# A change to a kernel

A Trainium2 kernel in raw Bass. Each change is traced through the code before it is run; then its result is given, and at the end why.

## The inputs

From the reference program:

~~~python
D_MODEL = 1024
BATCH = 1
SEQ = 256
DEPTH = 2
N_HEADS_MLA = 8
MLA_QK_NOPE = 64
MLA_QK_ROPE = 32
MLA_V = 64
MLA_Q_RANK = 768
MLA_KV_RANK = 256
MLA_QK = MLA_QK_NOPE + MLA_QK_ROPE
N_HEADS_SB = 8
SB_HEAD = 64
N_HEADS_MOBA = 8
MOBA_HEAD = 64
MOBA_BLOCK = 256
MOBA_TOPK = 3
MOBA_Q_CHUNK = 32
Q_BLOCK = 128
ROPE_THETA = 500000.0
PARTIAL_ROPE_DIM = MOBA_HEAD // 4
D_FF = 4 * D_MODEL
N_BRANCH = 3
EPS = 1e-6
NEG_INF = -1e30
W_MLA = N_HEADS_MLA * MLA_V
W_SB = N_HEADS_SB * SB_HEAD
W_MOBA = N_HEADS_MOBA * MOBA_HEAD
IN_SPLITS = (MLA_Q_RANK, MLA_KV_RANK, MLA_QK_ROPE, 3 * W_SB, 3 * W_MOBA, N_BRANCH * D_MODEL)
D_IN = sum(IN_SPLITS)
SPLIT_POINTS = [int(v) for v in np.cumsum(IN_SPLITS)[:-1]]
GRID_W = 64
CTX_LEN = 256
D_MIX = D_MODEL
W_F = D_MIX // 4
W_ATT = D_MIX // 4
W_CONV = D_MIX // 4
W_POOL = D_MIX // 4
HEAD_DIM = 64
N_HEADS = W_ATT // HEAD_DIM
N_KV_HEADS = N_HEADS // 2
GQA = N_HEADS // N_KV_HEADS
KV_DIM = N_KV_HEADS * HEAD_DIM
F_HEADS = 4
def setup_inputs(seed=0):
    out = dict(first_inputs(seed))
    for name, value in second_inputs(seed + 1).items():
        if name != "x":
            out[name + "_2"] = value
    return out
def setup_inputs(seed=0):
    import zlib
    import numpy as np
    out = dict(_drawn_inputs(seed))
    spreads = {}
    factors = {'norm1_g': 4.847,
     'q_norm_g': 8.0,
     'kv_norm_g': 8.0,
     'final_norm_g': 2.745,
     'ctx_2': 6.793,
     'b_mod_2': 2.819,
     'q_gain_2': 28.794,
     'k_gain_2': 29.594,
     'conv_b_2': 43.37,
     'pool_scale_2': 4.818}
    for name, (base, spread) in spreads.items():
        noise = np.random.default_rng([zlib.crc32(name.encode()), seed]).standard_normal(out[name].shape)
        drawn = base * np.exp(spread * noise) if base else spread * noise
        out[name] = __import__('jax').numpy.asarray(drawn.astype(out[name].dtype))
    for name, factor in factors.items():
        out[name] = (out[name] * factor).astype(out[name].dtype)
    return out
~~~

## The kernel

This version passes the check below. Parts that the changes do not touch are left out, as marked.

~~~python
from contextlib import ExitStack
import numpy as np
import concourse.bass as bass
from concourse import mybir
F32 = mybir.dt.float32
F32R = mybir.dt.float32r
BF16 = mybir.dt.bfloat16
I32 = mybir.dt.int32
ACT = mybir.ActivationFunctionType
ALU = mybir.AluOpType
AX_X = mybir.AxisListType.X
P = 128
D = 1024
KT = D // P
S = 256
TT = S // P
DEPTH = 2
# ... lines 18 to 22 left out
CW = 256
RAW = 5
SPLIT = 2
# ... lines 26 to 32 left out
MLA_SCALE = 1.0 / float(np.sqrt(QK))
HEAD_SCALE = 1.0 / 8.0
SBQ, SBK, SBV, QL, CKV, KPE = 0, 2, 4, 6, 9, 10
MBQ, MBK, MBV, UQ, UKV = 11, 13, 15, 17, 21
GB, WSB, GC, WMB, GA, WMLA, WOUT, FF = 22, 26, 28, 32, 34, 38, 40, 44
FF_ORDER = [("up", 0), ("up", 1), ("down", 0), ("up", 2), ("down", 1), ("up", 3), ("down", 2), ("down", 3)]
FF_STEPS = [(kind, q, c) for kind, q in FF_ORDER for c in range(4)]
N_CHUNKS = FF + len(FF_STEPS)
# ... lines 41 to 52 stand in the diff
    return WSB <= j < GC or WMB <= j < GA or WMLA <= j < WOUT
# ... lines 54 to 64 left out
K_IDENT, K_ONES, K_TRI, K_BLK, K_PAST, K_NEG = (i * P for i in range(6))
# ... lines 66 to 92 left out
class Links:
    def __init__(self, engine, sem):
        self.engine, self.sem, self.n = engine, sem, 0
    def __call__(self, instruction):
        self.n += 1
        instruction.then_inc(self.sem, 1)
        self.engine.wait_ge(self.sem, self.n)
class Memory:
    def __init__(self, nc, stack, tag):
        self.nc, self.stack, self.tag, self.sems = nc, stack, tag, []
    def sb(self, name, shape, dt=F32):
        return self.stack.enter_context(self.nc.sbuf_tensor(f"{self.tag}_{name}", shape, dt))
    def bank(self, name):
        return self.stack.enter_context(self.nc.psum_tensor(f"{self.tag}_{name}", [P, 512], F32))
    def sem(self, name):
        s = self.stack.enter_context(self.nc.semaphore(f"{self.tag}_{name}"))
        self.sems.append(s)
        return s
# ... lines 111 to 116 left out
def start_program(nc, a, keep):
# ... lines 118 to 126 stand in the diff
        turn = m.sb("turn", [P, 2, S])
        half = m.sb("half", [P, 2, S])
        banks = [m.bank(f"turn{i}") for i in range(4)]
        pos_ps = m.bank("pos")
        c_ps = m.bank("c")
        const_in, x_in, c_in, pos_in = (m.sem(n) for n in ("const_in", "x_in", "c_in", "pos_in"))
        pos_ready, pos_spread, turned, x_copied, c_turned = (
            m.sem(n) for n in ("pos_ready", "pos_spread", "turned", "x_copied", "c_turned"))
        c_expd, ang_ready, sin_ready, bf_ready, dve_link = (
            m.sem(n) for n in ("c_expd", "ang_ready", "sin_ready", "bf_ready", "dve_link"))
# ... lines 137 to 139 left out
        with nc.Block() as block:
            @block.sync
# ... lines 142 to 148 stand in the diff
                pe.wait_ge(const_in, 16)
                pe.wait_ge(x_in, 16)
                ident = k[:, K_IDENT:K_IDENT + P]
                for t in range(KT):
                    for tt in range(TT):
                        last = pe.transpose(banks[t // 2 % 4][:, (t % 2) * S + tt * P:(t % 2) * S + tt * P + P],
# ... lines 155 to 162 stand in the diff
            @block.scalar
            def _(act):
                act.wait_ge(const_in, 16)
# ... lines 166 to 172 stand in the diff
                                   ACT.Copy).then_inc(x_copied, 1)
# ... lines 174 to 177 left out
            def _(dve):
                link = Links(dve, dve_link)
                dve.wait_ge(pos_in, 16)
                dve.tensor_copy(pos_f[:], pos_i[:]).then_inc(pos_ready, 1)
# ... lines 182 to 188 stand in the diff
                link(dve.tensor_scalar(ang[:, 1, :], pos_ps[:, 0:S], col(COL_INV_MB), None, ALU.mult))
# ... lines 190 to 202 left out
def first_layers(nc, a, keep):
    with ExitStack() as stack:
        m = Memory(nc, stack, "first")
        raw = [m.sb(f"raw{i}", [P, SLOT]) for i in range(RAW)]
        w_hi = [m.sb(f"w_hi{i}", [P, SLOT], F32R) for i in range(SPLIT)]
        w_lo = [m.sb(f"w_lo{i}", [P, SLOT], F32R) for i in range(SPLIT)]
# ... lines 209 to 243 left out
# ... lines 244 to 253 stand in the diff
# ... lines 254 to 256 left out
# ... lines 257 to 268 stand in the diff
        rope_swapped, rope_cos, rope_done, kpe_spread = (
            m.sem(n) for n in ("rope_swapped", "rope_cos", "rope_done", "kpe_spread"))
# ... lines 271 to 273 left out
        arg_ready, arg_exp, prob_t_ready, o_hi_made, o_ready = (
            m.sem(n) for n in ("arg_ready", "arg_exp", "prob_t_ready", "o_hi_made", "o_ready"))
        gate_ready, merge_added, merged_hi, merged_ready = (
# ... lines 277 to 283 stand in the diff
        eps_col = k[:, K_COL + COL_EPS:K_COL + COL_EPS + 1]
# ... lines 285 to 287 left out
# ... lines 288 to 295 stand in the diff
# ... lines 296 to 329 left out
# ... lines 330 to 335 stand in the diff
            return [(n, s) for s in (2, 1, 0) for n, at in enumerate(PAIR_STEP) if at + s == j]
# ... lines 337 to 349 left out
        with nc.Fori(0, DEPTH) as layer:
            with nc.Block() as block:
                @block.sync
# ... lines 353 to 370 stand in the diff
# ... lines 371 to 375 left out
                def _(pe):
                    def product(out, wh, wl, xh, xl, nk, start=True, stop=True, first=None):
                        for t in range(nk):
# ... lines 379 to 382 left out
# ... lines 383 to 404 stand in the diff
                            last = pe.matmul(ssq, ones, sq[:, t, :], start=t == 0, stop=t == KT - 1)
# ... lines 406 to 492 left out
                    def chunk(j):
# ... lines 494 to 534 left out
                        else:
                            first = None
                            if j in (0, FF):
                                first = lambda t: (h_ready, 8 * (j == FF) + t + 1)
# ... lines 539 to 549 stand in the diff
                        for n, stage in pair_stage(j):
                            (scores, second_products, values)[stage](n)
                        if j == LAT_STEP[0]:
# ... lines 553 to 560 stand in the diff
                    link = Links(act, act_link)
# ... lines 562 to 568 left out
                    def squares(norm):
                        for t in range(0, KT, 2):
                            if norm == NORM2:
                                wait_evacuated(act, RING[WOUT + t // 2])
# ... lines 573 to 580 stand in the diff
                            act.activation(h_hi[:, t, :], full[:, t, :], ACT.Copy).then_inc(h_hi_made, 1)
# ... lines 582 to 668 left out
                    for j in range(N_CHUNKS):
# ... lines 670 to 682 left out
                        if WMLA <= j < WOUT:
                            for e in range(2):
                                t = 4 * (j - WMLA) + 2 * e
                                act.wait_ge(merge_added, 4 + 2 * (j - WMLA) + e + 1)
                                act.activation(h_hi[:, t:t + 2, :], merged[:, t:t + 2, :], ACT.Copy).then_inc(
# ... lines 688 to 694 stand in the diff
                            pool.wait_ge(rope_swapped, rope_no[j] + 1)
                            pool.tensor_tensor(t, t, table(kind, 0, lo, hi, n), ALU.mult).then_inc(rope_cos, 1)
# ... lines 697 to 709 left out
                        if j in UP_NO:
                            n = UP_NO[j]
                            if n >= 2:
                                pool.wait_ge(ff_ready, n - 1)
                            wait_evacuated(pool, RING[j])
                            pool.tensor_tensor(relu_sq[n % 2], relu[n % 2], relu[n % 2], ALU.mult).then_inc(relu_sqd, 1)
                @block.vector
                def _(dve):
                    link = Links(dve, dve_link)
                    def split(j):
                        dve.wait_ge(hi_made, j + 1)
                        nk, ncol = shape_of(j)
                        dve.tensor_tensor(w_lo[j % SPLIT][:, 0:nk * ncol], raw[place["chunk", j] % RAW][:, 0:nk * ncol],
# ... lines 723 to 734 stand in the diff
                        dve.wait_ge(ssq_used, norm + 1)
# ... lines 736 to 740 left out
                    def spread(t, n):
                        return t[:].rearrange("p (a t) -> p a t", a=1).broadcast_to([P, n, S])
# ... lines 743 to 748 stand in the diff
# ... lines 749 to 854 left out
                    def residual(t, bank, gate_at):
                        for c in range(2):
                            last = dve.scalar_tensor_tensor(
                                out=keep.x[:, t + c, :], in0=bank[:, c * S:(c + 1) * S],
# ... lines 859 to 864 stand in the diff
                    split(1)
                    for j in range(N_CHUNKS):
# ... lines 867 to 873 left out
                        if j == WOUT:
# ... lines 875 to 880 stand in the diff
                        if WMLA <= j < WOUT:
                            for e in range(2):
                                t = 4 * (j - WMLA) + 2 * e
# ... lines 884 to 888 left out
W2 = P
RAW2 = 5
NAMES2 = ["q", "q", "k", "v", "za", "za", "uf", "uf", "zf", "zf", "cb", "cb", "cc", "cc", "ch", "ch", "zc", "zc",
          "up", "up", "zp", "zp"]
# ... lines 893 to 901 stand in the diff
# ... lines 902 to 905 left out
    at = np.where((i[:, None] % HD) < 32, n[None, :] // GRID_W, n[None, :] % GRID_W).astype(np.float32)
# ... lines 907 to 915 left out
        rows = slice(tt * P, (tt + 1) * P)
# ... lines 917 to 919 left out
        lo = np.clip(n - width // 2, 0, S)
        hi = np.clip(n + width - width // 2, 0, S)
# ... lines 922 to 926 left out
def second_start(nc, a, keep, keep2):
# ... lines 928 to 941 stand in the diff
        ident = k[:, K_IDENT:K_IDENT + P]
        eps_col = k[:, K_COL + COL_EPS:K_COL + COL_EPS + 1]
# ... lines 944 to 952 stand in the diff
            @block.tensor
            def _(pe):
                for t in range(KT):
                    if t % 4 == 0:
# ... lines 957 to 965 stand in the diff
# ... lines 966 to 970 left out
            def _(act):
# ... lines 972 to 976 left out
# ... lines 977 to 985 stand in the diff
                                   ACT.Copy).then_inc(copied, 1)
            @block.vector
            def _(dve):
# ... lines 989 to 991 left out
                dve.wait_ge(cols_ready, 1)
# ... lines 993 to 1003 stand in the diff
    link(dve.scalar_tensor_tensor(out=var, in0=var, scalar=-0.5, in1=rstd, op0=ALU.mult, op1=ALU.mult))
    link(dve.tensor_tensor(var, var, rstd, ALU.mult))
    link(dve.scalar_tensor_tensor(out=rstd, in0=var, scalar=1.5, in1=rstd, op0=ALU.add, op1=ALU.mult))
def second_layer(nc, a, keep, keep2, l):
# ... lines 1008 to 1010 left out
    with ExitStack() as stack:
        m = Memory(nc, stack, f"second{l}")
        raw = [m.sb(f"raw{i}", [P, KT, W2]) for i in range(RAW2)]
        w_hi = [m.sb(f"w_hi{i}", [P, KT, W2], F32R) for i in range(SPLIT)]
        w_lo = [m.sb(f"w_lo{i}", [P, KT, W2], F32R) for i in range(SPLIT)]
# ... lines 1016 to 1037 left out
        var, guess, rstd = prob_t[0], prob_t[1], m.sb("rstd", [P, 512])
        nmax, psums, rsum = m.sb("nmax", [P, 2]), m.sb("psums", [P, 2]), m.sb("rsum", [P, 2])
# ... lines 1040 to 1058 stand in the diff
        qk_swapped = m.sem("qk_swapped")
# ... lines 1060 to 1064 left out
        act_link, dve_link = m.sem("act_link"), m.sem("dve_link")
        k = keep.consts
        k2 = keep2.consts
        ident, ones, blk = (k[:, c:c + P] for c in (K_IDENT, K_ONES, K_BLK))
        eps_col = k[:, K_COL + COL_EPS:K_COL + COL_EPS + 1]
# ... lines 1070 to 1075 left out
        step_no = {s: n for n, s in enumerate(steps)}
        chunks = [j for kind, j in steps if kind == "w"]
        chunk_no = {j: n for n, j in enumerate(chunks)}
        done_at = {j: step_no["w", j] + 1 for j in chunks}
        jobs = [(s, h) for s in range(SEQ2) for h in range(4)]
        job_step = [10 + 2 * n for n in range(len(jobs))] if ctx_out else [10 + 3 * n for n in range(len(jobs))]
# ... lines 1082 to 1097 stand in the diff
            return 2 * S if NAMES2[j] == "k" else T
# ... lines 1099 to 1116 left out
            return silu[name][:, j, 0:T], slice(0, P), first + j, slice(0, T)
# ... lines 1118 to 1125 stand in the diff
                    sp.dma_start(rows[at:at + n, :], src).then_inc(rows_in, 16)
# ... lines 1127 to 1148 stand in the diff
                        for g in range(4):
# ... lines 1150 to 1153 left out
            def _(pe):
                def product(out, wh, wl, xh, xl, order):
                    for n, t in enumerate(order):
                        pe.matmul(out, wh(t), xh(t), start=n == 0, stop=False, skip_group_check=True)
                        pe.matmul(out, wh(t), xl(t), start=False, stop=False, skip_group_check=True)
# ... lines 1159 to 1181 stand in the diff
                    wait_evacuated(pe, i)
                    pe.wait_ge(ssq_used, 2 + i)
# ... lines 1184 to 1219 left out
                def unit(n):
# ... lines 1221 to 1277 left out
                    else:
                        for f in range(2):
                            wait_evacuated(pe, step_no["fourier_seq", f])
                        for f in range(2):
# ... lines 1282 to 1292 stand in the diff
                    for i, stage in job_stages(n):
# ... lines 1294 to 1311 stand in the diff
                    act.activation(rstd[:, 0:w], guess[:, 0:w], ACT.Exp, scale=-0.5).then_inc(rstd_guess, 1)
# ... lines 1313 to 1406 left out
# ... lines 1407 to 1415 stand in the diff
                    dve.tensor_scalar(var[:, 0:w], misc[:, 0:w], 1.0 / dim, EPS, ALU.mult, ALU.add).then_inc(ssq_used, 1)
                    dve.wait_ge(ssq_used, norm + 1)
                    v_, r_ = var[:, 0:w], rstd[:, 0:w]
# ... lines 1419 to 1434 stand in the diff
# ... lines 1435 to 1545 left out
# ... lines 1546 to 1552 stand in the diff
                        split(0)
                        split(1)
                for n in range(len(steps)):
                    for i, stage in job_stages(n):
                        if stage == 0:
                            after_scores(i)
                        elif stage == 2:
# ... lines 1560 to 1567 stand in the diff
        clear(nc, m.sems)
class Keep2:
# ... lines 1570 to 1582 stand in the diff
# ... lines 1583 to 1585 left out
        turned, copied, stored = m.sem("turned"), m.sem("copied"), m.sem("stored")
# ... lines 1587 to 1610 left out
        keep = Keep(Memory(nc, stack, "keep"))
# ... lines 1612 to 1644 left out
~~~

## The check

Each version is built for the chip and then run in the instruction-level simulator with its race detector on. The run must end, and the outputs must be finite and agree with the reference within bounds. A version can fail by a data race, a semaphore race, a deadlock, NaN or inf, wrong values, a read of memory that it has not written, or a refusal by the build. The simulator fills memory that was never written with NaN and refuses most reads of bytes that still belong to an earlier tile.

## Change 1, to the kernel above

~~~diff
--- before.py
+++ after.py
@@ -41,12 +41,17 @@
 PAIR_STEP = [6, 8, 10, 12, 17, 19, 21, 23, 25, 27, 29, 31]
 SB, MB, MLA = range(3)
 ADA_FIRST = 8
-ADA_STEP = {0: 8, 1: 9, 2: 10, 3: 11, 4: 12, 5: 13, 15: 14, 16: 15, 34: 16, 35: 17, 36: 18, 37: 19,
-            45: 20, 46: 21, 47: 22, 48: 23}
+SUM_STEP = {("ada", g): j for g, j in zip(range(8, 24), (0, 2, 4, 6, 8, 21, 24, 27, 28, 31, 32, 33, 47, 51, 55, 59))}
+SUM_STEP.update({("mod2", g): j for g, j in zip(range(12), (1, 5, 9, 22, 25, 29, 45, 49, 53, 57, 61, 65))})
+SUM_ORDER = [("ada", g) for g in range(ADA_FIRST)] + sorted(SUM_STEP, key=SUM_STEP.get)
+SUMS = [(item, v) for item in SUM_ORDER for v in ((0,) if item[0] == "ada" else (1, 2))]
+SUM_LAG = 3
+SUM_SLOTS = 3
+N_MOD2 = 24
 LAT_STEP = (12, 14)
 SPREAD_STEP = 16
-R_ADA, R_N1, R_N2, R_QN, R_KVN = 0, 48, 56, 64, 70
-N_ROWS = 72
+R_ADA, R_N1, R_N2, R_QN, R_KVN, R_MOD2 = 0, 48, 56, 64, 70, 72
+N_ROWS = R_MOD2 + N_MOD2
 def is_down(j):
     return j >= FF and FF_STEPS[j - FF][0] == "down"
 def is_out(j):
@@ -118,9 +123,9 @@
     with ExitStack() as stack:
         m = Memory(nc, stack, "start")
         x_tok = m.sb("x_tok", [P, TT, D])
-        c_rows = m.sb("c_rows", [KT, P])
-        c_exp = m.sb("c_exp", [P, KT])
-        c_col = m.sb("c_col", [P, KT])
+        c_rows = m.sb("c_rows", [3 * KT, P])
+        c_exp = m.sb("c_exp", [P, 3 * KT])
+        c_col = m.sb("c_col", [P, 3 * KT])
         pos_i = m.sb("pos_i", [1, S], I32)
         pos_f = m.sb("pos_f", [1, S])
         ang = m.sb("ang", [P, 2, S])
@@ -142,7 +147,8 @@
             def _(sp):
                 sp.dma_start(k[:], a["consts1"]).then_inc(const_in, 16)
                 sp.dma_start(x_tok[:], a["x"].rearrange("b (t p) d -> p (b t) d", p=P)).then_inc(x_in, 16)
-                sp.dma_start(c_rows[:], a["c"].rearrange("b (k p) -> (b k) p", p=P)).then_inc(c_in, 16)
+                for v, src in enumerate((a["c"][0], a["c_2"][0], a["c_ctx_2"])):
+                    sp.dma_start(c_rows[v * KT:(v + 1) * KT, :], src.rearrange("(k p) -> k p", p=P)).then_inc(c_in, 16)
                 sp.dma_start(pos_i[:], a["positions"]).then_inc(pos_in, 16)
             @block.tensor
             def _(pe):
@@ -155,8 +161,8 @@
                                             x_tok[:, tt, t * P:(t + 1) * P], ident)
                     if t % 2:
                         last.then_inc(turned, 1)
-                pe.wait_ge(c_in, 16)
-                pe.transpose(c_ps[:, 0:KT], c_rows[:], k[0:KT, K_IDENT:K_IDENT + KT]).then_inc(c_turned, 1)
+                pe.wait_ge(c_in, 48)
+                pe.transpose(c_ps[:, 0:3 * KT], c_rows[:], k[0:3 * KT, K_IDENT:K_IDENT + 3 * KT]).then_inc(c_turned, 1)
                 pe.wait_ge(pos_ready, 1)
                 pe.matmul(pos_ps[:, 0:S], k[0:1, K_ONES:K_ONES + P], pos_f[:], start=True, stop=True).then_inc(
                     pos_spread, 1)
@@ -166,7 +172,7 @@
                 act.activation(keep.ident_bf[:], k[:, K_IDENT:K_IDENT + P], ACT.Copy).then_inc(bf_ready, 1)
                 act.activation(keep.neg_bf[:], k[:, K_NEG:K_NEG + P], ACT.Copy).then_inc(bf_ready, 1)
                 act.wait_ge(c_turned, 1)
-                act.activation(c_exp[:], c_ps[:, 0:KT], ACT.Exp, scale=-1.0).then_inc(c_expd, 1)
+                act.activation(c_exp[:], c_ps[:, 0:3 * KT], ACT.Exp, scale=-1.0).then_inc(c_expd, 1)
                 for i in range(4):
                     act.wait_ge(turned, i + 1)
                     act.activation(keep.x[:, 2 * i:2 * i + 2, :], banks[i][:].rearrange("p (k t) -> p k t", k=2),
@@ -182,7 +188,9 @@
                 dve.wait_ge(c_expd, 1)
                 link(dve.tensor_scalar(c_exp[:], c_exp[:], 1.0, None, ALU.add))
                 link(dve.reciprocal(c_col[:], c_exp[:]))
-                link(dve.tensor_tensor(keep.c[:], c_col[:], c_ps[:, 0:KT], ALU.mult))
+                link(dve.tensor_tensor(keep.c[:], c_col[:].rearrange("p (v k) -> p v k", v=3),
+                                       c_ps[:, 0:3 * KT].rearrange("p (v k) -> p v k", v=3), ALU.mult))
+                dve.memset(keep.mod2[:], 0.0)
                 dve.wait_ge(pos_spread, 1)
                 dve.wait_ge(const_in, 16)
                 dve.tensor_scalar(ang[:, 0, :], pos_ps[:, 0:S], col(COL_INV_MLA), None, ALU.mult)
@@ -244,10 +252,10 @@
         rows = m.sb("rows", [N_ROWS, P])
         cols = m.sb("cols", [P, N_ROWS])
         mod = m.sb("mod", [P, 48])
+        sums = m.sb("sums", [P, SUM_SLOTS, CW])
         amp = m.sb("amp", [P, 2, KT])
         var = m.sb("var", [P, S])
         rstd = m.sb("rstd", [P, S])
-        newton = m.sb("newton", [P, S])
         dense = [m.bank(f"dense{i}") for i in range(2)]
         misc = m.bank("misc")
         s_bank = [m.bank(f"s{i}") for i in range(2)]
@@ -257,12 +265,14 @@
         ssq = misc[:, 0:S]
         mod_ps = misc[:, S:S + 48]
         cols_ps = misc[:, S + 64:S + 64 + N_ROWS]
+        mod2_ps = misc[:, S + 160:S + 160 + 2 * N_MOD2]
         rows_in = m.sem("rows_in")
         raw_in = [m.sem(f"raw_in{i}") for i in range(RAW)]
         evacuated = [m.sem(f"evacuated{i}") for i in range(2)]
         hi_made, lo_made, unit_done = (m.sem(n) for n in ("hi_made", "lo_made", "unit_done"))
-        cols_turned, cols_ready, gemv_done, mod_read = (
-            m.sem(n) for n in ("cols_turned", "cols_ready", "gemv_done", "mod_read"))
+        cols_turned, cols_ready, summed_pool, summed_dve, columns_done, mod_read, mod2_kept = (
+            m.sem(n) for n in ("cols_turned", "cols_ready", "summed_pool", "summed_dve", "columns_done", "mod_read",
+                               "mod2_kept"))
         sq_ready, ssq_done, rstd_guess, ssq_used, full_ready, h_hi_made, h_ready = (
             m.sem(n) for n in ("sq_ready", "ssq_done", "rstd_guess", "ssq_used", "full_ready", "h_hi_made", "h_ready"))
         lat_scaled, lat_hi_made, lat_ready = (m.sem(n) for n in ("lat_scaled", "lat_hi_made", "lat_ready"))
@@ -277,7 +287,7 @@
             m.sem(n) for n in ("gate_ready", "merge_added", "merged_hi", "merged_ready"))
         relu_ready, relu_sqd, ff_hi_made, ff_ready = (
             m.sem(n) for n in ("relu_ready", "relu_sqd", "ff_hi_made", "ff_ready"))
-        act_link, dve_link = m.sem("act_link"), m.sem("dve_link")
+        act_link, dve_link, pool_link = m.sem("act_link"), m.sem("dve_link"), m.sem("pool_link")
         k = keep.consts
         ident, ones = k[:, K_IDENT:K_IDENT + P], k[:, K_ONES:K_ONES + P]
         tri, past = k[:, K_TRI:K_TRI + P], k[:, K_PAST:K_PAST + P]
@@ -288,8 +298,7 @@
         past2 = past.rearrange("p (a t) -> p a t", a=1).broadcast_to([P, 2, P])
         stream = [("ada", g) for g in range(ADA_FIRST)]
         for j in range(N_CHUNKS):
-            if j - 2 in ADA_STEP:
-                stream.append(("ada", ADA_STEP[j - 2]))
+            stream += [item for item in SUM_ORDER if SUM_STEP.get(item) == j - 2]
             stream.append(("chunk", j))
         place = {item: n for n, item in enumerate(stream)}
         def shape_of(j):
@@ -330,6 +339,27 @@
         def landed(engine, item):
             n = place[item]
             engine.wait_ge(raw_in[n % RAW], 16 * (n // RAW + 1))
+        by_dve = [n < ADA_FIRST and n % 2 == 1 for n in range(len(SUMS))]
+        summed_no = [sum(by_dve[i] == by_dve[n] for i in range(n + 1)) for n in range(len(SUMS))]
+        last_sum = {item: n for n, (item, v) in enumerate(SUMS)}
+        def wait_summed(engine, n):
+            engine.wait_ge(summed_dve if by_dve[n] else summed_pool, summed_no[n])
+        def columns_before(j):
+            return sum(item not in SUM_STEP or SUM_STEP[item] + SUM_LAG <= j for item, _ in SUMS)
+        def sum_rows(engine, link, n):
+            item, v = SUMS[n]
+            landed(engine, item)
+            if n >= SUM_SLOTS:
+                engine.wait_ge(columns_done, n - SUM_SLOTS + 1)
+            w = raw[place[item] % RAW][:].rearrange("p (k c) -> p k c", k=KT)
+            out = sums[:, n % SUM_SLOTS, :]
+            link(engine.tensor_scalar(out, w[:, 0, :], keep.c[:, v, 0:1], None, ALU.mult))
+            for t in range(1, KT):
+                step = engine.scalar_tensor_tensor(out=out, in0=w[:, t, :], scalar=keep.c[:, v, t:t + 1], in1=out,
+                                                   op0=ALU.mult, op1=ALU.add)
+                if t < KT - 1:
+                    link(step)
+            step.then_inc(summed_dve if by_dve[n] else summed_pool, 1)
         def wait_evacuated(engine, u):
             engine.wait_ge(evacuated[u % 2], u // 2 + 1)
         def pair_stage(j):
@@ -353,18 +383,18 @@
                 def _(sp):
                     one = bass.ds(layer, 1)
                     for name, at, n in (("b_ada", R_ADA, 48), ("norm1_g", R_N1, 8), ("norm2_g", R_N2, 8),
-                                        ("q_norm_g", R_QN, 6), ("kv_norm_g", R_KVN, 2)):
+                                        ("q_norm_g", R_QN, 6), ("kv_norm_g", R_KVN, 2), ("b_mod_2", R_MOD2, N_MOD2)):
                         sp.dma_start(rows[at:at + n, :], a[name][one].rearrange("a (k p) -> (a k) p", p=P)).then_inc(
                             rows_in, 16)
                     for n, (kind, i) in enumerate(stream):
                         if n >= RAW:
                             old, o = stream[n - RAW]
-                            if old == "ada":
-                                sp.wait_ge(gemv_done, o + 1)
+                            if old == "chunk":
+                                sp.wait_ge(lo_made, o + 1)
                             else:
-                                sp.wait_ge(lo_made, o + 1)
-                        if kind == "ada":
-                            src = a["w_ada"][one, :, i * CW:(i + 1) * CW]
+                                wait_summed(sp, last_sum[old, o])
+                        if kind != "chunk":
+                            src = a["w_ada" if kind == "ada" else "w_mod_2"][one, :, i * CW:(i + 1) * CW]
                             dst = raw[n % RAW][:].rearrange("p (k c) -> p k c", k=KT)
                         else:
                             name, r0, c0 = source_of(i)
@@ -383,22 +413,24 @@
                             last = pe.matmul(out, wl(t), xh(t), start=False, stop=stop and t == nk - 1,
                                              skip_group_check=True)
                         return last
-                    def gemv(g):
-                        landed(pe, ("ada", g))
-                        pe.wait_ge(cols_ready, 1)
-                        if g >= ADA_FIRST:
-                            pe.wait_ge(ssq_used, 1 if g < 14 else 3 if g < 20 else 4)
-                            pe.wait_ge(mod_read, 1 if g < 20 else 3)
-                        w = raw[place["ada", g] % RAW][:].rearrange("p (k c) -> p k c", k=KT)
+                    def columns(n, j):
+                        (kind, g), v = SUMS[n]
+                        wait_summed(pe, n)
+                        pe.wait_ge(ssq_used, 4 if j >= FF else 1 + sum(j >= at for at in LAT_STEP))
+                        if n >= ADA_FIRST:
+                            pe.wait_ge(mod_read, 3 if j >= FF else 1)
                         for c in range(2):
-                            for t in range(KT):
-                                last = pe.matmul(mod_ps[:, 2 * g + c:2 * g + c + 1], w[:, t, c * P:(c + 1) * P],
-                                                 keep.c[:, t:t + 1], start=t == 0, stop=t == KT - 1)
-                        last.then_inc(gemv_done, 1)
+                            t = 2 * g + c
+                            out = mod_ps[:, t:t + 1] if kind == "ada" else mod2_ps[:, 2 * t + v - 1:2 * t + v]
+                            last = pe.matmul(out, sums[:, n % SUM_SLOTS, c * P:(c + 1) * P], ones[:, 0:1], start=True,
+                                             stop=True)
+                        last.then_inc(columns_done, 1)
                     def sum_squares(norm):
                         if norm:
                             pe.wait_ge(ssq_used, norm)
                             pe.wait_ge(mod_read, 2)
+                        else:
+                            pe.wait_ge(cols_ready, 1)
                         for t in range(KT):
                             if t % 2 == 0:
                                 pe.wait_ge(sq_ready, 4 * (norm == NORM2) + t // 2 + 1)
@@ -539,11 +571,11 @@
                             if j == WOUT:
                                 first = lambda t: (merged_ready, t // 2 + 1)
                             by_features(two(bank_of(u)), wh, wl, h_hi, h_lo, KT, first=first).then_inc(unit_done, 1)
-                    pe.wait_ge(rows_in, 80)
+                    pe.wait_ge(rows_in, 96)
                     pe.transpose(cols_ps, rows[:], k[0:N_ROWS, K_IDENT:K_IDENT + N_ROWS]).then_inc(cols_turned, 1)
-                    for g in range(ADA_FIRST):
-                        gemv(g)
                     sum_squares(NORM1)
+                    for n in range(ADA_FIRST):
+                        columns(n, 0)
                     for j in range(N_CHUNKS):
                         if j == FF:
                             sum_squares(NORM2)
@@ -553,8 +585,8 @@
                             latent_squares(NORM_Q)
                         if j == LAT_STEP[1]:
                             latent_squares(NORM_KV)
-                        if j in ADA_STEP:
-                            gemv(ADA_STEP[j])
+                        for n in range(columns_before(j - 1), columns_before(j)):
+                            columns(n, j)
                         chunk(j)
                 @block.scalar
                 def _(act):
@@ -573,8 +605,8 @@
                             act.activation(sq[:, t:t + 2, :], keep.x[:, t:t + 2, :], ACT.Square).then_inc(sq_ready, 1)
                     def rstd_start(norm, dim):
                         act.wait_ge(ssq_done, norm + 1)
-                        link(act.activation(newton[:], ssq, ACT.Ln, bias=eps_col, scale=1.0 / dim))
-                        act.activation(rstd[:], newton[:], ACT.Exp, scale=-0.5).then_inc(rstd_guess, 1)
+                        link(act.activation(rstd[:], ssq, ACT.Ln, bias=eps_col, scale=1.0 / dim))
+                        act.activation(rstd[:], rstd[:], ACT.Exp, scale=-0.5).then_inc(rstd_guess, 1)
                     def h_high(n):
                         for t in range(KT):
                             act.wait_ge(full_ready, 8 * n + t + 1)
@@ -688,7 +720,13 @@
                                     merged_hi, 1)
                 @block.gpsimd
                 def _(pool):
+                    link = Links(pool, pool_link)
+                    for n in range(0, ADA_FIRST, 2):
+                        sum_rows(pool, link, n)
                     for j in range(N_CHUNKS):
+                        for n, (item, _) in enumerate(SUMS):
+                            if SUM_STEP.get(item) == j:
+                                sum_rows(pool, link, n)
                         if j in ropes:
                             t, lo, hi, kind, _ = ropes[j]
                             n = t.shape[1]
@@ -723,12 +761,19 @@
                                           w_hi[j % SPLIT][:, 0:nk * ncol].bitcast(F32), ALU.subtract).then_inc(
                                               lo_made, 1)
                     def modulation(n):
-                        lo, hi, made = ((0, 16, 8), (16, 24, 20), (24, 40, 20), (40, 48, 24))[n]
-                        dve.wait_ge(gemv_done, made)
+                        lo, hi, made = ((0, 16, columns_before(0)), (16, 24, columns_before(WOUT)),
+                                        (24, 40, columns_before(WOUT)), (40, 48, len(SUMS)))[n]
+                        dve.wait_ge(columns_done, made)
                         dve.wait_ge(cols_ready, 1)
                         dve.tensor_tensor(mod[:, lo:hi], mod_ps[:, lo:hi], cols[:, R_ADA + lo:R_ADA + hi],
                                           ALU.add).then_inc(mod_read, 1)
                         dve.wait_ge(mod_read, n + 1)
+                    def second_modulation():
+                        dve.wait_ge(mod2_kept, 1)
+                        for v in range(2):
+                            dve.tensor_tensor(keep.mod2[:, DEPTH - 1, :, v],
+                                              mod2_ps.rearrange("p (k v) -> p k v", v=2)[:, :, v],
+                                              cols[:, R_MOD2:R_MOD2 + N_MOD2], ALU.add)
                     def rstd_end(norm, dim):
                         dve.wait_ge(rstd_guess, norm + 1)
                         dve.tensor_scalar(var[:], ssq, 1.0 / dim, EPS, ALU.mult, ALU.add).then_inc(ssq_used, 1)
@@ -743,6 +788,9 @@
                     def norm_x(n, norm):
                         rstd_end(norm, D)
                         link(dve.tensor_tensor(full[:], keep.x[:], spread(rstd, KT), ALU.mult))
+                        if n == 0:
+                            for i in range(1, ADA_FIRST, 2):
+                                sum_rows(dve, link, i)
                         modulation(2 * n)
                         link(dve.scalar_tensor_tensor(out=amp[:, n, :], in0=mod[:, 24 * n + 8:24 * n + 16], scalar=1.0,
                                                       in1=cols[:, (R_N1, R_N2)[n]:(R_N1, R_N2)[n] + KT], op0=ALU.add,
@@ -859,6 +907,7 @@
                                 scalar=mod[:, gate_at + t + c:gate_at + t + c + 1], in1=keep.x[:, t + c, :],
                                 op0=ALU.mult, op1=ALU.add)
                         return last
+                    dve.tensor_copy(keep.mod2[:, 0], keep.mod2[:, 1]).then_inc(mod2_kept, 1)
                     norm_x(0, NORM1)
                     split(0)
                     h_low(0)
@@ -875,6 +924,7 @@
                             modulation(1)
                         if j == N_CHUNKS - 4:
                             modulation(3)
+                            second_modulation()
                         evacuate(j)
                         if j + SPLIT < N_CHUNKS:
                             split(j + SPLIT)
@@ -893,9 +943,8 @@
 N_IN2 = len(NAMES2)
 POOL_WINDOWS = (2, 4, 8, 16)
 GRID_W = 64
-R2_MOD, R2_NORM, R2_CW, R2_CB, R2_PS, R2_QG, R2_KG = 0, 24, 32, 38, 40, 42, 43
-N_ROWS2 = 44
-ADA2_FIRST = 16
+R2_NORM, R2_CW, R2_CB, R2_PS, R2_QG, R2_KG = 0, 8, 14, 16, 18, 19
+N_ROWS2 = 20
 K2_COS, K2_SIN, K2_FD, K2_FN, K2_POOL = 0, S, 2 * S, 3 * S, 7 * S
 N_CONST2 = 15 * S
 def constants_second():
@@ -928,14 +977,12 @@
     with ExitStack() as stack:
         m = Memory(nc, stack, "turnover")
         sq, ctx_tok = m.sb("sq", [P, KT, S]), m.sb("ctx_tok", [P, TT, D])
-        rows, cols = m.sb("rows", [3 * KT, P]), m.sb("cols", [P, 3 * KT])
-        c_exp = m.sb("c_exp", [P, 2 * KT])
+        rows, cols = m.sb("rows", [KT, P]), m.sb("cols", [P, KT])
         var, rstd = m.sb("var", [P, S]), m.sb("rstd", [P, S])
         ssq, cols_ps = m.bank("ssq"), m.bank("cols_ps")
         banks = [m.bank(f"turn{i}") for i in range(4)]
-        rows_in, ctx_in, const_in, turned, copied, cols_turned, cols_ready, c_expd = (
-            m.sem(n) for n in ("rows_in", "ctx_in", "const_in", "turned", "copied", "cols_turned", "cols_ready",
-                               "c_expd"))
+        rows_in, ctx_in, const_in, turned, copied, cols_turned, cols_ready = (
+            m.sem(n) for n in ("rows_in", "ctx_in", "const_in", "turned", "copied", "cols_turned", "cols_ready"))
         sq_ready, ssq_done, rstd_guess, act_link, dve_link = (
             m.sem(n) for n in ("sq_ready", "ssq_done", "rstd_guess", "act_link", "dve_link"))
         k = keep.consts
@@ -944,9 +991,7 @@
         with nc.Block() as block:
             @block.sync
             def _(sp):
-                sp.dma_start(rows[0:KT, :], a["final_norm_g"].rearrange("(k p) -> k p", p=P)).then_inc(rows_in, 16)
-                sp.dma_start(rows[KT:2 * KT, :], a["c_2"].rearrange("b (k p) -> (b k) p", p=P)).then_inc(rows_in, 16)
-                sp.dma_start(rows[2 * KT:3 * KT, :], a["c_ctx_2"].rearrange("(k p) -> k p", p=P)).then_inc(rows_in, 16)
+                sp.dma_start(rows[:], a["final_norm_g"].rearrange("(k p) -> k p", p=P)).then_inc(rows_in, 16)
                 sp.dma_start(ctx_tok[:], a["ctx_2"].rearrange("b (t p) d -> p (b t) d", p=P)).then_inc(ctx_in, 16)
                 sp.dma_start(keep2.consts[:], a["consts2"]).then_inc(const_in, 16)
                 sp.wait_ge(const_in, 16)
@@ -957,9 +1002,8 @@
                         pe.wait_ge(sq_ready, t // 4 + 1)
                     last = pe.matmul(ssq[:, 0:S], k[:, K_ONES:K_ONES + P], sq[:, t, :], start=t == 0, stop=t == KT - 1)
                 last.then_inc(ssq_done, 1)
-                pe.wait_ge(rows_in, 48)
-                pe.transpose(cols_ps[:, 0:3 * KT], rows[:], k[0:3 * KT, K_IDENT:K_IDENT + 3 * KT]).then_inc(
-                    cols_turned, 1)
+                pe.wait_ge(rows_in, 16)
+                pe.transpose(cols_ps[:, 0:KT], rows[:], k[0:KT, K_IDENT:K_IDENT + KT]).then_inc(cols_turned, 1)
                 pe.wait_ge(ctx_in, 16)
                 for t in range(KT):
                     for tt in range(TT):
@@ -977,9 +1021,7 @@
                 link(act.activation(rstd[:], ssq[:, 0:S], ACT.Ln, bias=eps_col, scale=1.0 / D))
                 act.activation(rstd[:], rstd[:], ACT.Exp, scale=-0.5).then_inc(rstd_guess, 1)
                 act.wait_ge(cols_turned, 1)
-                act.activation(cols[:], cols_ps[:, 0:3 * KT], ACT.Copy).then_inc(cols_ready, 1)
-                act.wait_ge(cols_ready, 1)
-                act.activation(c_exp[:], cols[:, KT:3 * KT], ACT.Exp, scale=-1.0).then_inc(c_expd, 1)
+                act.activation(cols[:], cols_ps[:, 0:KT], ACT.Copy).then_inc(cols_ready, 1)
                 for i in range(4):
                     act.wait_ge(turned, i + 1)
                     act.activation(keep2.xc[:, 2 * i:2 * i + 2, :], banks[i][:].rearrange("p (k t) -> p k t", k=2),
@@ -993,11 +1035,6 @@
                 for t in range(KT):
                     dve.scalar_tensor_tensor(out=keep.x[:, t, :], in0=keep.x[:, t, :], scalar=cols[:, t:t + 1],
                                              in1=rstd[:], op0=ALU.mult, op1=ALU.mult)
-                dve.wait_ge(c_expd, 1)
-                link(dve.tensor_scalar(c_exp[:], c_exp[:], 1.0, None, ALU.add))
-                link(dve.reciprocal(c_exp[:], c_exp[:]))
-                dve.tensor_tensor(keep2.c[:].rearrange("p k v -> p v k"), c_exp[:].rearrange("p (v k) -> p v k", v=2),
-                                  cols[:, KT:3 * KT].rearrange("p (v k) -> p v k", v=2), ALU.mult)
         clear(nc, m.sems)
 def newton_step(dve, link, ssq, var, rstd, dim):
     link(dve.tensor_scalar(var, ssq, 1.0 / dim, EPS, ALU.mult, ALU.add))
@@ -1040,19 +1077,18 @@
         wf = m.sb("wf", [P, 2, S])
         wp = m.sb("wp", [P, 2, P])
         rows, cols = m.sb("rows", [N_ROWS2, P]), m.sb("cols", [P, N_ROWS2])
-        mod, amp = m.sb("mod", [P, 24, 2]), m.sb("amp", [P, 2, KT])
+        amp = m.sb("amp", [P, 2, KT])
+        mod = keep.mod2[:, l]
         dense = [m.bank(f"dense{i}") for i in range(2)]
         misc = m.bank("misc")
         s_bank, t_bank = [m.bank(f"s{i}") for i in range(2)], [m.bank(f"t{i}") for i in range(2)]
         o_bank = m.bank("o")
-        mod_ps = misc[:, 0:48]
-        cols_ps = misc[:, 64:64 + N_ROWS2]
+        cols_ps = misc[:, 0:N_ROWS2]
         rows_in, small_in = m.sem("rows_in"), m.sem("small_in")
         raw_in = [m.sem(f"raw_in{i}") for i in range(RAW2)]
         evacuated = [m.sem(f"evacuated{i}") for i in range(2)]
-        hi_made, lo_made, unit_done, cols_turned, cols_ready, gemv_done, mod_read, blank = (
-            m.sem(n) for n in ("hi_made", "lo_made", "unit_done", "cols_turned", "cols_ready", "gemv_done",
-                               "mod_read", "blank"))
+        hi_made, lo_made, unit_done, cols_turned, cols_ready, blank = (
+            m.sem(n) for n in ("hi_made", "lo_made", "unit_done", "cols_turned", "cols_ready", "blank"))
         sq_ready, ssq_done, rstd_guess, ssq_used, full_ready, h_hi_made, h_ready = (
             m.sem(n) for n in ("sq_ready", "ssq_done", "rstd_guess", "ssq_used", "full_ready", "h_hi_made", "h_ready"))
         qk_scaled, qk_cos, qk_ready, k_moved = (m.sem(n) for n in ("qk_scaled", "qk_cos", "qk_ready", "k_moved"))
@@ -1082,16 +1118,8 @@
         def job_stages(n):
             return [(i, s) for s in (2, 1, 0) for i, at in enumerate(job_step) if at + s == n]
         qk_step = {4: 0, 5: 1, 6: 2}
-        gate_step = {step_no["w", chunks[8 + i]]: ADA2_FIRST + i for i in range(8)}
-        stream = [("ada", g) for g in range(ADA2_FIRST)]
-        for c, j in enumerate(chunks):
-            if c and step_no["w", chunks[c - 1]] in gate_step:
-                stream.append(("ada", gate_step[step_no["w", chunks[c - 1]]]))
-            stream.append(("chunk", j))
-        place = {item: n for n, item in enumerate(stream)}
-        def landed(engine, item):
-            n = place[item]
-            engine.wait_ge(raw_in[n % RAW2], 16 * (n // RAW2 + 1))
+        def landed(engine, c):
+            engine.wait_ge(raw_in[c % RAW2], 16 * (c // RAW2 + 1))
         def wait_evacuated(engine, n):
             engine.wait_ge(evacuated[n % 2], n // 2 + 1)
         def width(j):
@@ -1118,8 +1146,7 @@
         with nc.Block() as block:
             @block.sync
             def _(sp):
-                for src, at, n in ((a["b_mod_2"][l].rearrange("(k p) -> k p", p=P), R2_MOD, 24),
-                                   (a["norm_g_2"][l].rearrange("(k p) -> k p", p=P), R2_NORM, 8),
+                for src, at, n in ((a["norm_g_2"][l].rearrange("(k p) -> k p", p=P), R2_NORM, 8),
                                    (a["conv_w_2"][l].rearrange("w (k p) -> (w k) p", p=P), R2_CW, 6),
                                    (a["conv_b_2"][l].rearrange("(k p) -> k p", p=P), R2_CB, 2),
                                    (a["pool_scale_2"][l].rearrange("(k p) -> k p", p=P), R2_PS, 2)):
@@ -1127,22 +1154,16 @@
                 for name, at in (("q_gain_2", R2_QG), ("k_gain_2", R2_KG)):
                     for i in range(2):
                         sp.dma_start(rows[at:at + 1, i * HD:(i + 1) * HD], a[name][l:l + 1, :]).then_inc(rows_in, 16)
-                for n, (kind, i) in enumerate(stream):
-                    if n >= RAW2:
-                        old, o = stream[n - RAW2]
-                        if old == "ada":
-                            sp.wait_ge(gemv_done, o + 1)
-                        else:
-                            sp.wait_ge(lo_made, chunk_no[o] + 1)
-                    if kind == "ada":
-                        src = a["w_mod_2"][l, :, i * W2:(i + 1) * W2]
-                    elif i < N_IN2:
+                for c, i in enumerate(chunks):
+                    if c >= RAW2:
+                        sp.wait_ge(lo_made, c - RAW2 + 1)
+                    if i < N_IN2:
                         src = a["w_in_2"][l, :, i * W2:(i + 1) * W2]
                     else:
                         src = a["w_out_2"][l, :, (i - N_IN2) * W2:(i - N_IN2 + 1) * W2]
-                    sp.dma_start(raw[n % RAW2][:], src.rearrange("(k p) c -> p k c", p=P)).then_inc(
-                        raw_in[n % RAW2], 16)
-                    if n == ADA2_FIRST:
+                    sp.dma_start(raw[c % RAW2][:], src.rearrange("(k p) c -> p k c", p=P)).then_inc(
+                        raw_in[c % RAW2], 16)
+                    if c == RAW2:
                         sp.dma_start(wf[:], a["w_fourier_2"][l].rearrange("(k p) c -> p k c", p=P)).then_inc(
                             small_in, 16)
                         sp.wait_ge(blank, 1)
@@ -1159,23 +1180,12 @@
                         last = pe.matmul(out, wl(t), xh(t), start=False, stop=n == len(order) - 1,
                                          skip_group_check=True)
                     return last
-                def gemv(g):
-                    landed(pe, ("ada", g))
-                    if g >= ADA2_FIRST:
-                        pe.wait_ge(ssq_used, 5)
-                        pe.wait_ge(mod_read, 1)
-                    for t in range(KT):
-                        last = pe.matmul(mod_ps[:, 2 * g:2 * g + 2], raw[place["ada", g] % RAW2][:, t, :],
-                                         keep2.c[:, t, :], start=t == 0, stop=t == KT - 1)
-                    last.then_inc(gemv_done, 1)
                 def sum_squares(s):
                     for t in range(KT):
                         if t % 2 == 0:
                             pe.wait_ge(sq_ready, 4 * s + t // 2 + 1)
-                        if t == 0:
-                            pe.wait_ge(mod_read, 1)
-                            if s:
-                                pe.wait_ge(ssq_used, s)
+                        if t == 0 and s:
+                            pe.wait_ge(ssq_used, s)
                         last = pe.matmul(misc[:, 0:S], ones, sq[:, t, :], start=t == 0, stop=t == KT - 1)
                     last.then_inc(ssq_done, 1)
                 def head_squares(i):
@@ -1282,11 +1292,9 @@
                             last = pe.matmul(bank[:, 0:T], wf[:, f, j * P:(j + 1) * P], yf[:, f, 0:T], start=f == 0,
                                              stop=f == 1)
                     last.then_inc(unit_done, 1)
-                pe.wait_ge(rows_in, 16 * 9)
+                pe.wait_ge(rows_in, 16 * 8)
                 pe.transpose(cols_ps, rows[:], k[0:N_ROWS2, K_IDENT:K_IDENT + N_ROWS2]).then_inc(cols_turned, 1)
                 pe.wait_ge(cols_ready, 1)
-                for g in range(ADA2_FIRST):
-                    gemv(g)
                 for s in range(2):
                     sum_squares(s)
                 for n in range(len(steps)):
@@ -1294,18 +1302,15 @@
                         (scores, by_keys, values)[stage](i)
                     if n in qk_step:
                         head_squares(qk_step[n])
-                    if n in gate_step:
-                        gemv(gate_step[n])
                     unit(n)
             @block.scalar
             def _(act):
                 link = Links(act, act_link)
                 def split(c):
-                    j = chunks[c]
-                    landed(act, ("chunk", j))
+                    landed(act, c)
                     if c >= SPLIT:
                         act.wait_ge(unit_done, done_at[chunks[c - SPLIT]])
-                    act.activation(w_hi[c % SPLIT][:], raw[place["chunk", j] % RAW2][:], ACT.Copy).then_inc(hi_made, 1)
+                    act.activation(w_hi[c % SPLIT][:], raw[c % RAW2][:], ACT.Copy).then_inc(hi_made, 1)
                 def rstd_start(norm, dim, w):
                     act.wait_ge(ssq_done, norm + 1)
                     link(act.activation(guess[:, 0:w], misc[:, 0:w], ACT.Ln, bias=eps_col, scale=1.0 / dim))
@@ -1407,9 +1412,8 @@
             def _(dve):
                 link = Links(dve, dve_link)
                 def split(c):
-                    j = chunks[c]
                     dve.wait_ge(hi_made, c + 1)
-                    dve.tensor_tensor(w_lo[c % SPLIT][:], raw[place["chunk", j] % RAW2][:],
+                    dve.tensor_tensor(w_lo[c % SPLIT][:], raw[c % RAW2][:],
                                       w_hi[c % SPLIT][:].bitcast(F32), ALU.subtract).then_inc(lo_made, 1)
                 def rstd_end(norm, dim, w):
                     dve.wait_ge(rstd_guess, norm + 1)
@@ -1419,16 +1423,6 @@
                     link(dve.scalar_tensor_tensor(out=v_, in0=v_, scalar=-0.5, in1=r_, op0=ALU.mult, op1=ALU.mult))
                     link(dve.tensor_tensor(v_, v_, r_, ALU.mult))
                     link(dve.scalar_tensor_tensor(out=r_, in0=v_, scalar=1.5, in1=r_, op0=ALU.add, op1=ALU.mult))
-                def modulation(n):
-                    lo, hi = ((0, 16), (16, 24))[n]
-                    dve.wait_ge(gemv_done, hi)
-                    dve.wait_ge(cols_ready, 1)
-                    for s in range(2):
-                        last = dve.tensor_tensor(mod[:, lo:hi, s],
-                                                 mod_ps.rearrange("p (k v) -> p k v", v=2)[:, lo:hi, s],
-                                                 cols[:, R2_MOD + lo:R2_MOD + hi], ALU.add)
-                    last.then_inc(mod_read, 1)
-                    dve.wait_ge(mod_read, n + 1)
                 def norm_x(s):
                     x = (keep.x, keep2.xc)[s]
                     rstd_end(s, D, S)
@@ -1546,7 +1540,7 @@
                 for n, (kind, j) in enumerate(steps):
                     if kind == "w" and j < N_IN2 and NAMES2[j] in silu:
                         silu_no[n] = len(silu_no)
-                modulation(0)
+                dve.wait_ge(cols_ready, 1)
                 for s in range(2):
                     norm_x(s)
                     if s == 0:
@@ -1560,8 +1554,6 @@
                             after_values(i)
                     if n in qk_step:
                         head_norm(qk_step[n])
-                    if n == step_no["w", N_IN2]:
-                        modulation(1)
                     evacuate(n)
                     if steps[n][0] == "w" and chunk_no[steps[n][1]] + SPLIT < len(chunks):
                         split(chunk_no[steps[n][1]] + SPLIT)
@@ -1570,13 +1562,13 @@
     def __init__(self, m):
         self.consts = m.sb("consts2", [P, N_CONST2])
         self.xc = m.sb("xc", [P, KT, S])
-        self.c = m.sb("c2", [P, KT, 2])
 class Keep:
     def __init__(self, m):
         self.consts = m.sb("consts", [P, N_CONST1])
         self.ident_bf = m.sb("ident_bf", [P, P], BF16)
         self.neg_bf = m.sb("neg_bf", [P, P], BF16)
-        self.c = m.sb("c", [P, KT])
+        self.c = m.sb("c", [P, 3, KT])
+        self.mod2 = m.sb("mod2", [P, DEPTH, N_MOD2, 2])
         self.x = m.sb("x", [P, KT, S])
 def finish(nc, a, keep, out):
     with ExitStack() as stack:
~~~

### Trace

1. Hunks in order.
   - Constants: `SUM_STEP`, `SUMS`, `SUM_LAG`=3, `SUM_SLOTS`=3, `N_ROWS`=96.
   - Start: `c_rows` has 24 rows, `c_in` reaches 48, `keep.c` is [P,3,KT], `keep.mod2` is zeroed.
   - First layers, buffers: `sums` is added, `newton` is removed, `mod2_ps` sits in bank `misc`, and new semaphores appear.
   - First layers, stream and helpers: `sum_rows`, `columns_before`, and new SP waits.
   - PE: `columns` replaces `gemv`, and `sum_squares(NORM1)` moves first.
   - ACT: Ln and Exp both write `rstd`.
   - Pool: gains `sum_rows`.
   - DVE: odd early sums, new modulation counts, `second_modulation`, and a copy mod2[1] to mod2[0].
   - Turnover: the c work is removed.
   - Second layer: the gemv, the modulation and the ada stream are removed; `rows` is 20 tall; `mod` becomes `keep.mod2[:, l]`.
   - Keep classes: fields are adjusted.

2. Start. Three DMAs of 16 meet `pe.wait_ge(c_in, 48)`, the full total, so all have landed, as the Trainium skill's DMA page requires. The transpose takes 24 partitions and the 24x24 identity. `c_exp` and `c_col` are written over all 24 columns. The product reads `c_ps` after `c_expd`, with one PSUM input only. `keep.c` v=0 is c, 1 is c_2, 2 is c_ctx_2. `mod2` is fully zeroed on DVE. Closed.

3. Layout of `misc`, in fp32 columns: ssq 0..255, mod 256..303, cols 320..415, mod2 416..463. Nothing overlaps and all is below 512. Does `start=True` in `columns` spoil the others? The Trainium skill's PSUM page says it clears bits, not data, over the bank. Each columns matmul is a complete one-matmul group, and ssq groups are issued whole on PE, so no open sum is cut. The mod2 values written early stay readable. Hidden users of columns 392..463 cannot be checked.

4. Arithmetic. `sums[p,c]` = sum over t of w[p,t,c]·c[p,t]; the ones matmul sums p. K=128, M=128, N=1, output [128,1]. For `mod2`, column 2(2g+c)+v-1 reaches 47 for g=11. `second_modulation` reads k-major with v innermost, which matches.

5. Counts. `SUMS` holds 8+16+24=48. `columns_before(0)`=8. `columns_before(40)`: ada steps at or below 37 are 12 items (g 8..19), mod2 gives 6 items (12 sums), so 32. That covers mod 16..39. The last sum is step 65, its columns come at PE j=68, and modulation(3) at j=72 waits for 48. The steps are distinct, so the sort is the issue order.

6. Slot recycling in `sums`. Sum n waits columns_done ≥ n-2, which is columns(n-3), the same slot's last reader.
   - First trips: pool n=0, 2, then 4 at ≥2; DVE n=1, 3 at ≥1, 5 at ≥3, 7 at ≥5. PE runs columns 0..7 in order, gated by ssq_used ≥1, which DVE raises before its sums. No cycle.
   - Step 0: n=8 waits 6. Step 2: n=11 waits 9, i.e. columns(8) at PE j=3; PE needs chunks 0..2 for that.
   - Middle: step 29, n=28 waits columns(25), step 27+3, so PE j=30 while pool stands at 29. Columns before 30 need sums up to n=25, finished already. `UQ` chunks end at 20, so by the printed names no rotation is pending at 29.
   - Last: n=47 waits columns(44), PE j=64. Closed.

7. Raw ring. Stream: ada0..7, chunk0 (8), chunk1 (9), ada8 (10), chunk2 (11), mod2_0 (12), chunk3 (13), ada9 (14), chunk4 (15). Chunk0 waits for ada3's DVE sum, `summed_dve` 2; chunk4 waits for ada8, pool sum 8. In the densest run chunk s+4 waits for item s, whose pool wait needs PE at most at s+1, so no cycle. For mod2, `last_sum` names v=2, so the slot is released only after both passes. The counts in `summed_no` are per engine.

8. Could ACT take chunk0 before its norm work? Chunk0 now needs DVE's sum 3, which follows `rstd_end` and so ACT's `rstd_start`. ACT's prologue is left out. DVE's printed order is `norm_x(0, NORM1)` then `split(0)`; an ACT order of the same kind is free of a cycle, but it cannot be confirmed.

9. PE on `misc`. `sum_squares(NORM1)` waits for `cols_ready`, so the copy of cols is over. The removed gemv held that same wait ahead of the squares, so no new demand falls on the copier. Columns with n≥8 wait for mod_read 1; from FF on, 3. No columns fall in j=37..47, so modulation(1) and (2) after count 32 meet no PE writer, apart from `sum_squares(NORM2)`, which waits for mod_read 2 and is finished before `rstd_end`. Bank collisions are closed by these waits.

10. New wait at j=12: step 9 gives two columns there, with ssq_used ≥ 2 right after `latent_squares(NORM_Q)` and before `chunk(12)`. Can DVE raise 2 before `evacuate(12)`? The latent calls are in left-out lines; seven of them stand before the printed `evacuate(j)`. If they act at j=12, the wait is met. The old wait for 3 at j=15 fixes NORM_KV no later than before `evacuate(15)`, which does not settle 12. It stays a small risk.

11. Same-engine hazards. Every accumulation step but the last is followed by `link`; the last raises `summed_*`, and the next sum writes another slot. The pool's operands are SBUF only. Whether the builder takes `scalar_tensor_tensor` on that engine, the Trainium skill does not say directly. Ln into `rstd` precedes Exp by one link and stands behind the same ssq_done wait as the old Exp, so it adds no unordered writer.

12. `mod2` across the layer loop. Iteration 0: mod2[0] takes zeros, mod2[1] takes layer 0. Iteration 1: mod2[0] takes layer 0, mod2[1] takes layer 1. `mod2_kept` orders the overwrite after the copy. `b_mod_2` rows 72..95 are part of `cols`; six DMAs give 96.

13. Second layer. Rows: 8+6+2+2+1+1=20; DMAs 4+4=8, wait 128. Cols use `misc` 0..19, and PE waits for `cols_ready` before the squares. `mod` was written in an earlier block. Chunk c uses slot c%5 and waits lo_made c-4, the fifth older chunk. The `blank` wait now follows chunk 5 instead of chunk 0, which is looser. In turnover one DMA of 16 and 8 columns agree.

14. Space: first layers gain 3072-1024 bytes for sums less newton, plus about 96 for cols and 448 in keep, some 2.5 KiB. The full total cannot be formed.

15. Weighing: no printed line shows a fault. The riskiest new access is PE writing `misc` beside the ssq and mod readers, closed by `pe.wait_ge(ssq_used, 4 if j >= FF else 1 + sum(...))` together with the mod_read wait. Left over are a hang at j=12 or at ACT's prologue, and a refusal of the pool operation. The forecast is a pass.

Verdict before the run: it passes the check (chance of passing: 77 in 100).

### Result

The version was refused by the build.

~~~text
ValueError: I-5890: Engine Pool is invalid for TensorScalarPtr instruction. Must be DVE. A scalar_tensor_tensor runs only on the Vector engine (DVE), and the compiler refuses the program. Use nc.vector.scalar_tensor_tensor
  line 1609, in program: first_layers(nc, a, keep)
  line 721, in first_layers: @block.gpsimd
  line 725, in _: sum_rows(pool, link, n)
  line 358, in sum_rows: step = engine.scalar_tensor_tensor(out=out, in0=w[:, t, :], scalar=keep.c[:, v, t:t + 1], in1=out,
~~~

## Trying a fix

The message refuses a `scalar_tensor_tensor` on Pool, an instruction that must be on DVE. The route is line 725 in the Pool block to line 358 in `sum_rows`. Change 1 gives both engines one body, and `by_dve` leaves 44 of 48 sums to Pool, beginning with n=0. Step 11 left this acceptance open. The preceding `tensor_scalar` built, and `pool.tensor_tensor` already stands in the kernel. A repair can split each Pool multiply-add into those two, with ordered scratch. Moving all sums to DVE would undo the division of work. `rows` is idle after its transpose and can hold half of `CW`; widening its partitions to `P` should cost no allocated bytes. Pool must wait for `cols_turned` and each sum's end. Apart from the second `sum_rows(pool, link, n)`, in the chunk loop, no other printed Pool line has this slip.

~~~diff
--- before.py
+++ after.py
@@ -250,5 +250,5 @@
         psums = m.sb("psums", [P, 2, 2])
         rsum = m.sb("rsum", [P, 2, 2])
-        rows = m.sb("rows", [N_ROWS, P])
+        rows = m.sb("rows", [P, P])
         cols = m.sb("cols", [P, N_ROWS])
         mod = m.sb("mod", [P, 48])
@@ -356,9 +356,18 @@
             link(engine.tensor_scalar(out, w[:, 0, :], keep.c[:, v, 0:1], None, ALU.mult))
             for t in range(1, KT):
-                step = engine.scalar_tensor_tensor(out=out, in0=w[:, t, :], scalar=keep.c[:, v, t:t + 1], in1=out,
-                                                   op0=ALU.mult, op1=ALU.add)
-                if t < KT - 1:
-                    link(step)
+                if by_dve[n]:
+                    step = engine.scalar_tensor_tensor(out=out, in0=w[:, t, :], scalar=keep.c[:, v, t:t + 1], in1=out,
+                                                       op0=ALU.mult, op1=ALU.add)
+                    if t < KT - 1:
+                        link(step)
+                    continue
+                for h in range(2):
+                    at = slice(h * P, (h + 1) * P)
+                    link(engine.tensor_scalar(rows[:], w[:, t, at], keep.c[:, v, t:t + 1], None, ALU.mult))
+                    step = engine.tensor_tensor(out[:, at], out[:, at], rows[:], ALU.add)
+                    if t < KT - 1 or h == 0:
+                        link(step)
             step.then_inc(summed_dve if by_dve[n] else summed_pool, 1)
+            wait_summed(engine, n)
         def wait_evacuated(engine, u):
             engine.wait_ge(evacuated[u % 2], u // 2 + 1)
@@ -573,5 +582,5 @@
                             by_features(two(bank_of(u)), wh, wl, h_hi, h_lo, KT, first=first).then_inc(unit_done, 1)
                     pe.wait_ge(rows_in, 96)
-                    pe.transpose(cols_ps, rows[:], k[0:N_ROWS, K_IDENT:K_IDENT + N_ROWS]).then_inc(cols_turned, 1)
+                    pe.transpose(cols_ps, rows[0:N_ROWS, :], k[0:N_ROWS, K_IDENT:K_IDENT + N_ROWS]).then_inc(cols_turned, 1)
                     sum_squares(NORM1)
                     for n in range(ADA_FIRST):
@@ -722,4 +731,5 @@
                 def _(pool):
                     link = Links(pool, pool_link)
+                    pool.wait_ge(cols_turned, 1)
                     for n in range(0, ADA_FIRST, 2):
                         sum_rows(pool, link, n)
~~~

Pool's sums now use only `tensor_scalar` and `tensor_tensor`. The `cols_turned` wait orders the first scratch write after the `rows` DMAs and the transpose, and the final `wait_summed` protects scratch reuse. SP issues the row DMAs before the stream, so the new wait closes no cycle. `pool_link` rises to 44·28 = 1232 per layer. The main risk is a hidden fault: the unconfirmed waits at j=12, ACT's left-out prologue, or a left-out use of `misc`. Chance of passing: 70 in 100.

The patched version passed the check.

The run confirms that the patched version builds and passes the check; it was not run on a chip. The patch cures the fault for the check and keeps the sums on both engines. It replaces the fused multiply-add, which Pool may not issue, by two instructions for each half of the columns, and it makes Pool's first sums wait for the transpose. The closing `wait_summed` also falls on DVE, which uses no scratch; no run tested it alone. That `rows` is idle afterwards rested on left-out lines too.

## Why change 1 failed

The rule comes from the build: the fused `scalar_tensor_tensor` belongs to the Vector engine, wherever its operands lie. Before the change PE formed these products in `gemv`, every printed `scalar_tensor_tensor` was issued by `dve`, and the printed compute calls on `pool` were `tensor_tensor` only. The refused opcode therefore never reached Pool in the printed lines.

On a chip. The build refuses this version, so no program exists and nothing reaches a chip.

The trace in hindsight. Step 11 met the deciding line and left it open: "Whether the builder takes `scalar_tensor_tensor` on that engine". Step 15 then kept "a refusal of the pool operation" as a leftover beside a pass at 77. The operands were checked to be in SBUF, but the opcode was not settled. Its "no printed line shows a fault" is false: the printed `step = engine.scalar_tensor_tensor(`, reached through `sum_rows(pool, link, n)`, is the refused call. The old kernel's printed calls, named above, were a warning.

The doubts of steps 8 and 10, about ACT's prologue and about j=12, are no fault shown by the run: the patched version keeps `SUM_STEP`, `SUM_LAG` and the waits in `columns`, and it passes.

To carry over. When a helper takes the engine as a parameter, check each opcode in it against every engine it is called with, not only the memory of its operands. A `scalar_tensor_tensor` reached from a gpsimd block is refused by the build.
